# A change to a kernel

A Trainium2 kernel in raw Bass. Each change is traced through the code before it is run; then its result is given, and at the end why.

## The inputs

From the reference program:

~~~python
D_MODEL = 1024
BATCH = 1
SEQ = 128
DEPTH = 2
DEC_BATCH = 1
DEC_SEQ = 256
PAST_LEN = 128
GRID_W = 64
N_HEAD_A = 4
HD_A = 64
DV_A = 2 * HD_A
WIDTH_A = N_HEAD_A * DV_A
N_HEAD_B = 4
DK_B = 128
DV_B = 128
WIDTH_B = N_HEAD_B * DV_B
N_HEAD_C = 8
N_KV_C = 2
HD_C = 64
WIDTH_C = N_HEAD_C * HD_C
N_BRANCH = 3
D_FF = 2816
CHUNK = 64
Q_BLOCK = 128
ROPE_THETA = 10000.0
EPS = 1e-6
COL_SIZES = (
    N_HEAD_A * 2 * HD_A, N_HEAD_A * 2 * HD_A, WIDTH_A,
    N_HEAD_B * DK_B, WIDTH_B, N_HEAD_B * DK_B, N_HEAD_B * DK_B, WIDTH_B,
    WIDTH_C, N_KV_C * HD_C, N_KV_C * HD_C,
    N_BRANCH * D_MODEL,
)
COL_SPLITS = tuple(int(s) for s in np.cumsum(COL_SIZES)[:-1])
D_IN = int(sum(COL_SIZES))
kernel_name = 'hybrid_diffusion_prefix_trunk_step'
_drawn_inputs = setup_inputs
def setup_inputs(seed: int = 0) -> dict:
    key = jax.random.key(seed)
    ks = jax.random.split(key, 32)
    nrm = jax.random.normal
    f32 = jnp.float32
    d = D_MODEL
    return {
        'x_prompt': nrm(ks[0], (BATCH, SEQ, d), f32),
        'x_sample': nrm(ks[1], (DEC_BATCH, DEC_SEQ, d), f32),
        'c': nrm(ks[2], (DEC_BATCH, d), f32),
        'cache_a_k': nrm(ks[3], (DEC_BATCH, DEPTH, PAST_LEN, N_HEAD_A, 2 * HD_A), f32),
        'cache_a_v': nrm(ks[4], (DEC_BATCH, DEPTH, PAST_LEN, N_HEAD_A, DV_A), f32),
        'state_hgrn': nrm(ks[5], (DEC_BATCH, DEPTH, 2, N_HEAD_B, DK_B, DV_B), f32),
        'cache_c_k': nrm(ks[6], (DEC_BATCH, DEPTH, PAST_LEN, N_KV_C, HD_C), f32),
        'cache_c_v': nrm(ks[7], (DEC_BATCH, DEPTH, PAST_LEN, N_KV_C, HD_C), f32),
        'c_ctx': nrm(ks[8], (d,), f32),
        'ada_w': nrm(ks[9], (DEPTH, d, 9 * d), f32) * d ** -0.5,
        'ada_b': 0.02 * nrm(ks[10], (DEPTH, 9 * d), f32),
        'norm_pre': 1.0 + 0.05 * nrm(ks[11], (DEPTH, 3, d), f32),
        'norm_post': 1.0 + 0.05 * nrm(ks[12], (DEPTH, 3, d), f32),
        'ffn_gate': nrm(ks[13], (DEPTH, 2, d, D_FF), f32) * d ** -0.5,
        'ffn_up': nrm(ks[14], (DEPTH, 2, d, D_FF), f32) * d ** -0.5,
        'ffn_down': nrm(ks[15], (DEPTH, 2, D_FF, d), f32) * D_FF ** -0.5,
        'w_in': nrm(ks[16], (DEPTH, d, D_IN), f32) * d ** -0.5,
        'diff_lambda': 0.1 * nrm(ks[17], (DEPTH, 4, HD_A), f32),
        'diff_subln': 1.0 + 0.05 * nrm(ks[18], (DEPTH, DV_A), f32),
        'hgrn_lb': 0.5 * nrm(ks[19], (2, DEPTH, N_HEAD_B * DK_B), f32),
        'hgrn_gnorm': 1.0 + 0.05 * nrm(ks[20], (DEPTH, DV_B), f32),
        'gqa_qnorm': 1.0 + 0.05 * nrm(ks[21], (DEPTH, HD_C), f32),
        'gqa_knorm': 1.0 + 0.05 * nrm(ks[22], (DEPTH, HD_C), f32),
        'w_branch_a': nrm(ks[23], (DEPTH, WIDTH_A, d), f32) * WIDTH_A ** -0.5,
        'w_branch_b': nrm(ks[24], (DEPTH, WIDTH_B, d), f32) * WIDTH_B ** -0.5,
        'w_branch_c': nrm(ks[25], (DEPTH, WIDTH_C, d), f32) * WIDTH_C ** -0.5,
        'w_out': nrm(ks[26], (DEPTH, d, d), f32) * d ** -0.5,
    }
def setup_inputs(seed=0):
    import zlib
    import numpy as np
    out = dict(_drawn_inputs(seed))
    spreads = {}
    factors = {'state_hgrn': 8.0, 'gqa_qnorm': 8.0}
    for name, (base, spread) in spreads.items():
        noise = np.random.default_rng([zlib.crc32(name.encode()), seed]).standard_normal(out[name].shape)
        drawn = base * np.exp(spread * noise) if base else spread * noise
        out[name] = __import__('jax').numpy.asarray(drawn.astype(out[name].dtype))
    for name, factor in factors.items():
        out[name] = (out[name] * factor).astype(out[name].dtype)
    return out
~~~

## The kernel

This version passes the check below. Parts that the changes do not touch are left out, as marked.

~~~python
from collections import namedtuple
from contextlib import ExitStack
import math
import numpy as np
import concourse.bass as bass
from concourse import mybir
D, SEQ, LAT, DEPTH, PAST = 1024, 128, 256, 2, 128
T = SEQ + LAT
NB = T // 128
KT = D // 128
FF = 2816
FT = FF // 128
HA, HB, HC, KVC = 4, 4, 8, 2
# ... lines 14 to 26 left out
C_ID, C_ONE, C_HEAD, C_SWAP, C_LAM, C_DUP, C_COS, C_SIN, C_N = 0, 128, 256, 384, 512, 516, 772, 1028, 1284
Unit = namedtuple("Unit", "kind nk width src dest k0 first last rhs tag n raw raw_turn split split_turn")
class Seen:
    def __init__(self):
        self.n = {}
    def start(self, key, value):
        self.n[key] = value
# ... lines 34 to 36 left out
    def value(self, key, back=0):
        return self.n.get(key, 0) - back
def build(nc, io, out):
# ... lines 40 to 48 left out
    hold, _ = at("hold", [128, 6, 1024], f32, o)
    h_hi, o = at("h_hi", [128, KT, T], f32r, o)
    h_lo, o = at("h_lo", [128, KT, T], f32r, o)
# ... lines 52 to 54 left out
    R = o
    act_hi, o = at("act_hi", [128, FT, T], f32r, R)
    act_lo, R_END = at("act_lo", [128, FT, T], f32r, o)
    x_out, _ = at("x_out", [128, NB, D], f32, R)
# ... lines 59 to 66 left out
    hold_b, _ = at("hold_b", [128, 3, 1024], f32, R + FT * T * 4)
    hold_a, _ = at("hold_a", [128, 4, 1024], f32, R + 4 * T * 4)
# ... lines 69 to 73 left out
    S_IN = R + P_TILES * T * 4
# ... lines 75 to 84 left out
    hold_sq, _ = at("hold_sq", [128, 3, 1024], f32, o - KT * T * 4)
# ... lines 86 to 122 left out
    c_sq, _ = at("c_sq", [128, 5, T], f32, S_IN)
# ... lines 124 to 141 left out
    k_sum, _ = at("k_sum", [128, HB * T], f32, W1)
    scan_b, _ = at("scan_b", [128, HB * T], f32, S_IN)
# ... lines 144 to 155 left out
    con, o = at("con", [128, C_N], f32, o)
# ... lines 157 to 191 left out
    ident, ones = con[:, C_ID:C_ID + 128], con[:, C_ONE:C_ONE + 128]
    head_ones, swap = con[:, C_HEAD:C_HEAD + 128], con[:, C_SWAP:C_SWAP + 128]
    with ExitStack() as ctx:
# ... lines 195 to 200 left out
        MOD = [Ab, S7]
# ... lines 202 to 210 left out
        names = ("const_in table_in mask_in rows_in lam_in_s lam_ready x_in xs_in rows_turned vec_ready c_ready c_zero x_turned x_copied x_ready "
                 "x_sq_ready y_sq_ready g_made c_made y_added c_added first_copied parts_ready x_sum_made cross_ready mg_factor_made spread_ready r_ready sum_ready root_ready norm_ready hh_ready h_ready silu_ready act_ready "
                 "dve_step act_step half_done gate_ready gate_free gated_made mg_hi_ready ada_used ada_copied mod_taken "
# ... lines 214 to 220 left out
        S = {n: sem(n) for n in names}
# ... lines 222 to 245 left out
        def between(units, riders, first=0, rest=0):
            out_, n, r = units[:first], len(units) - first - rest, len(riders) // 2
            for j, u in enumerate(units[first:]):
# ... lines 249 to 251 left out
        def beside(units, riders, first=0, rest=0):
            out_, n = units[:first], len(units) - first - rest
            for j, u in enumerate(units[first:]):
# ... lines 255 to 258 left out
        def paired(units):
            return [units[0], units[2], units[1], units[3], *units[4:]]
# ... lines 261 to 309 left out
        for name, units in PHASES.items():
            for j, u in enumerate(units):
# ... lines 312 to 324 left out
                units[j] = u
# ... lines 326 to 331 left out
        for name, units in PHASES.items():
# ... lines 333 to 343 left out
            for j, at_ in zip(PLACE, behind):
                if j < len(units):
                    BEHIND.setdefault(at_, []).append((name, j))
            if len(units) == GAP:
# ... lines 348 to 373 left out
        W = [u for units in PHASES.values() for u in units if u.kind == "w"]
        MOD_READY, groups = {(0, 1): 1, (0, 0): 2}, 2
        for u in [u for units in PHASES.values() for u in units if u.kind == "ada" and u.last and u.raw >= 0]:
            groups += 1
            MOD_READY[sum(m == u.tag for _, m in MOD_READY), u.tag] = groups
        END = {name: max([u.n + 1 for u in units if u.kind == "w"], default=0) for name, units in PHASES.items()}
# ... lines 380 to 393 left out
        def _(sp):
# ... lines 395 to 407 left out
            sp.dma_start(con[:, 0:C_DUP], io["consts"][:, 0:C_DUP]).then_inc(S["const_in"], 16)
# ... lines 409 to 420 left out
            sp.dma_start(con[:, C_DUP:], io["consts"][:, C_DUP:]).then_inc(S["table_in"], 16)
# ... lines 422 to 428 left out
        def _(pool):
            seen = Seen()
            def lows(upto):
                for u in W[seen.value("low"):min(upto, len(W))]:
# ... lines 433 to 468 left out
        def _(pe):
            seen = Seen()
            seen.start("act_ready", 1)
            def rows_of(rhs, k):
                if rhs == "mg":
                    return mg[k][0][:, k % 4, :], mg[k][1][:, k % 4, :]
                hi, lo = {"h": (h_hi, h_lo), "act": (act_hi, act_lo)}[rhs] if rhs in ("h", "act") else br[rhs[1]]
# ... lines 476 to 502 left out
            def ada_unit(u):
                pe.wait_ge(loaded[u.raw], 16 * (u.raw_turn + 1 + (RAW <= u.raw < RAW + 16)))
                g = u.n // KT
                if u.first and g >= 2:
                    pe.wait_ge(S["ada_copied"], g - 1)
                w = raw_of(u).rearrange("p (t q c) -> p q t c", q=4, c=32)
                for q in range(4):
                    mm = nc.tensor.matmul(MOD[g % 2][32 * q:32 * q + 32, 0:256].rearrange("p (t c) -> p t c", c=32),
                                          c_col[:, u.k0, :], w[:, q, :, :], start=u.first, stop=u.last, tile_position=(0, 32 * q))
                mm.then_inc(S["ada_used"], 1)
                if u.last:
                    seen.next("group")
            def first_pair(p_):
# ... lines 516 to 519 left out
                        pe.wait_ge(S["first_copied"], 2 * p_ - m)
                    elif m == 0 and u.first:
                        pe.wait_ge(S["x_ready"], KT)
                    dst = (S7, Ab)[m][:, 64 * p_:64 * p_ + 64]
                    w = raw_of(u).rearrange("p (k t q c) -> p k q t c", k=4, t=2, q=4)
                    for k in range(4):
                        for q in range(4):
                            mm = nc.tensor.matmul(dst[32 * q:32 * q + 32, :].rearrange("p (t c) -> p t c", c=32),
                                                  c_col[:, u.k0 + k, :], w[:, k, q, :, :], start=u.first and k == 0,
                                                  stop=u.last and k == 3, tile_position=(0, 32 * q))
                    mm.then_inc(S["ada_used"], 1)
                if p_ == 3:
                    seen.next("group", 2)
            def stream(units, moving=None):
                units = list(units)
                if callable(moving):
                    head = [u for u in units if u.kind == "w"][:4]
                    moving(head)
                    units = [u for u in units if u not in head]
                    moving = None
                n = 0
                for u in units:
                    if u.kind == "ada":
                        ada_unit(u)
                        continue
                    if moving and n < len(moving) - 1:
                        pe.wait_ge(S[moving[0]], moving[1 + n])
                    n += 1
                    pe.wait_ge(lo_ready[u.split], u.split_turn + 1)
                    if u.first:
                        pe.wait_ge(x_free[u.dest], seen.next(("xf", u.dest)))
                    for m in range(2):
                        mm = product(X[u.dest][:, m, 0:T], u, m, u.k0, u.first, u.last)
                        if m == 0 and u.last and u.tag == ("y", 3):
                            mm.then_inc(S["half_done"], 1)
                    mm.then_inc(unit_done[u.split], 1)
            def by_tiles(head):
                def part(u, k):
                    if k % 4 == 0:
                        pe.wait_ge(lo_ready[u.split], u.split_turn + 1)
                        if u.first:
                            pe.wait_ge(x_free[u.dest], seen.next(("xf", u.dest)))
                    for m in range(2):
                        mm = product(X[u.dest][:, m, 0:T], u, m, u.k0, k == 0, k == KT - 1, (k % 4,))
                    if k % 4 == 3:
                        mm.then_inc(unit_done[u.split], 1)
                opening = not seen.value("group")
                if opening:
                    for p_ in range(4):
                        if p_ < 3:
                            first_pair(p_ + 1)
                        for k in (2 * p_, 2 * p_ + 1):
                            pe.wait_ge(S["h_ready"], seen.next("h_ready"))
                            part(head[k // 4 * 2], k)
                            part(head[k // 4 * 2 + 1], k)
                    return
                for k in range(4):
                    pe.wait_ge(S["h_ready"], seen.next("h_ready"))
                    part(head[0], k)
                    part(head[1], k)
                for k in range(4, KT):
                    pe.wait_ge(S["h_ready"], seen.next("h_ready"))
                    part(head[2], k)
                for k in range(4, KT):
                    part(head[3], k)
            def tokens(rows):
                return [rows[:, b * 128:b * 128 + 128] for b in range(NB)]
            def token_sums(dst, rows, start, stop):
                for b, r in enumerate(tokens(rows)):
                    mm = nc.tensor.matmul(dst[:, 0:NB], r, pick[:, NB - 1 - b:2 * NB - 1 - b], start=start and b == 0,
                                          stop=stop and b == NB - 1)
                return mm
            def spread(dst, col):
                for b in range(NB):
                    mm = nc.tensor.transpose(dst[:, b * 128:b * 128 + 128], col[:, b:b + 1].broadcast_to([128, 128]), ident)
                mm.then_inc(S["spread_ready"], 1)
            def y_sums():
                pe.wait_ge(S["y_sq_ready"], seen.next("y_sq_ready", KT))
                pe.wait_ge(S["y_added"], seen.next("y_added", 6))
                token_sums(S5, prod[:, 0, :], True, False)
# ... lines 600 to 616 stand in the diff
                    ada_unit(u)
                pe.wait_ge(S["r_ready"], seen.next("r_ready"))
                spread(SPREAD[1], r_t)
                for u in units[7:]:
                    ada_unit(u)
                return by_tiles
            def x_sums():
                for k in range(KT):
                    pe.wait_ge(S["x_sq_ready"], seen.next("x_sq_ready"))
                    mm = token_sums(S5, sq[:, k, :], k == 0, k == KT - 1)
                mm.then_inc(S["sum_ready"], 1)
                pe.wait_ge(S["r_ready"], seen.next("r_ready"))
                spread(SPREAD[0], r_t)
            def c_sum(t):
                if t == 0:
                    pe.wait_ge(S["c_sq_ready"], seen.next("c_sq_ready"))
                else:
                    pe.wait_ge(S["c_raw_ready"], 5 * L + t)
                nc.tensor.matmul(S6[:, 0:T], head_ones, c_sq[:, t, :], start=True, stop=True).then_inc(S["c_sum_ready"], 1)
            def a_sums(h0):
                if h0:
                    pe.wait_ge(S["a_ln_ready"], 2 * L + 1)
                for h, d in ((h0, X[1][:, 1, 0:T]), (h0 + 1, S6[:, 0:T])):
                    mm = nc.tensor.matmul(d, ones, a_sq[:, h, :], start=True, stop=True)
                mm.then_inc(S["o_sum_ready"], 1)
            def head_sums():
                pe.wait_ge(S["o_sq_ready"], seen.next("o_sq_ready"))
                for h in range(4):
                    mm = nc.tensor.matmul(X[h // 2][:, h % 2, 0:T], ones, o_sq[:, h, :], start=True, stop=True)
                mm.then_inc(S["o_sum_ready"], 1)
            def turn_tokens(tile0, dests):
                for b, d in dests:
                    for h in range(4):
                        mm = nc.tensor.transpose(d[:, h * 128:h * 128 + 128],
                                                 proj[:, tile0 + h, b * 128:b * 128 + 128], ident)
                return mm
            def swaps(tile0, tiles, xb):
                for t in range(tiles):
                    mm = nc.tensor.matmul(X[xb][:, t // 2, t % 2 * 256:t % 2 * 256 + 256], swap,
                                          proj[:, tile0 + t, SEQ:T], start=True, stop=True)
                mm.then_inc(S["swap_ready"], 1)
            def attention(kind):
                def keys(h, b, c):
                    q = slice(64 * c, 64 * c + 64)
                    if kind == "a":
                        return [(0, proj[q, AK + h, 0:SEQ])] if b == 0 else \
                            [(0, ctx_kT[q, h, :]), (PAST, proj[q, AK + h, SEQ:T])]
                    kd = c_kd[q, h // 2, :]
                    return [(0, kd[:, PAST:PAST + SEQ])] if b == 0 else [(0, kd[:, 0:PAST]), (PAST, kd[:, PAST + SEQ:])]
                def score(n):
                    h, b = STEPS[n]
                    if n >= 2:
                        pe.wait_ge(S["turned_copied"], copied + n - 1)
                    for c in range(2):
                        for at_, k in keys(h, b, c):
                            mm = nc.tensor.matmul(X[n % 2][:, c, at_:at_ + k.shape[-1]],
                                                  proj[64 * c:64 * c + 64, (AQ if kind == "a" else CQ) + h,
                                                       b * 128:b * 128 + 128], k, start=True, stop=True)
                    mm.then_inc(S["scores_ready"], 1)
                def turn(n):
                    h, b = STEPS[n]
                    pe.wait_ge(S["comb_ready"], seen.next("comb_ready"))
                    for c in range(1 if kind == "a" else 2):
                        for kb in range(len(keys_of(b))):
                            src = comb[:, kb * 128:kb * 128 + 128] if kind == "a" else \
                                p[n % 2][:, c, kb * 128:kb * 128 + 128]
                            mm = nc.tensor.transpose(X[n % 2][:, c, kb * 128:kb * 128 + 128], src, ident)
                    mm.then_inc(S["turned_ready"], 1)
                def mix(n):
                    h, b = STEPS[n]
                    pe.wait_ge(S["turned_copied"], seen.next("turned_copied"))
                    if n >= 1:
                        pe.wait_ge(S["out_taken"], seen.next("out_taken"))
                    kbs = keys_of(b)
                    for c in range(1 if kind == "a" else 2):
                        for j, kb in enumerate(kbs):
                            if kind == "a":
                                v = ctx_v[:, h * 128:h * 128 + 128] if kb == 3 else v_nat[:, kb, h * 128:h * 128 + 128]
                            else:
                                v = c_vd[:, h // 2, kb, :, :].rearrange("p a c -> p (a c)")
# ... lines 697 to 699 left out
                copied = seen.value("turned_copied")
# ... lines 701 to 718 left out
            def recurrence():
                evicted("p", CQ - 1)
                turn_tokens(BI, [(0, X[0][:, 0, :]), (1, X[0][:, 1, :]), (2, X[1][:, 0, :])]).then_inc(S["nat_ready"], 1)
                pe.wait_ge(S["out_taken"], seen.value("out_taken"))
# ... lines 723 to 744 left out
                pe.wait_ge(S["lev_taken"], seen.value("lev_taken"))
                for d in range(2):
                    pe.wait_ge(S["k_dec_ready"], seen.next("k_dec_ready"))
                    for n in range(8):
                        mm = nc.tensor.transpose(X[0][:, n // 4, n % 4 * 128:n % 4 * 128 + 128],
                                                 k_st[:, n // 2, n % 2 * 128:n % 2 * 128 + 128], ident)
# ... lines 751 to 776 left out
            def mixer():
                pe.wait_ge(S["proj_ready"], seen.next("proj_ready", 6))
                pe.wait_ge(S["table_in"], 16)
                pe.wait_ge(S["ada_copied"], seen.value("group"))
# ... lines 781 to 784 left out
                for h in range(HA):
                    mm = nc.tensor.transpose(S6[:, h * 128:h * 128 + 128], ctx_k[:, h * 128:h * 128 + 128], ident)
# ... lines 787 to 797 left out
                pe.wait_ge(S["out_taken"], seen.value("out_taken"))
                swaps(CQ, 4, 0)
                pe.wait_ge(S["ctx_c_in"], seen.next("ctx_c_in", 32))
                nc.tensor.transpose(X[1][:, 0, 256:384], ctx_ck[:, :], ident)
                swaps(CK, 1, 1)
                for b in range(NB):
                    nc.tensor.transpose(S5[:, b * 128:b * 128 + 128], proj[:, CV, b * 128:b * 128 + 128], ident)
                nc.tensor.transpose(S5[:, 384:512], proj[:, CK, 0:SEQ], ident).then_inc(S["nat_ready"], 1)
# ... lines 806 to 812 left out
                for g in range(KVC):
                    mm = nc.tensor.matmul(X[1][:, g, :], con[:, C_DUP + g * 128:C_DUP + g * 128 + 128], c_kT[:, :],
# ... lines 815 to 831 left out
            for l in range(DEPTH):
                nc.tensor.transpose(S5[:, l * V_ROWS:(l + 1) * V_ROWS], rows[0:V_ROWS, l, :], ident[0:V_ROWS, 0:V_ROWS])
            nc.tensor.transpose(S5[:, 2 * V_ROWS:2 * V_ROWS + M_ROWS], rows[0:M_ROWS, 2, :],
                                ident[0:M_ROWS, 0:M_ROWS]).then_inc(S["rows_turned"], 1)
            pe.wait_ge(S["x_in"], 16)
            for b in range(NB):
# ... lines 838 to 841 left out
                for k in range(KT):
                    bank = (S7, S5)[k // 4][:, :] if b == 2 else X[b][:, k // 4, :]
                    mm = nc.tensor.transpose(bank[:, k % 4 * 128:k % 4 * 128 + 128],
                                             x_rows[:, b, k * 128:k * 128 + 128], ident)
# ... lines 846 to 861 left out
            pe.wait_ge(S["ada_copied"], seen.value("group"))
# ... lines 863 to 865 left out
            for c in range(4):
                pe.wait_ge(S["x_ready"], KT + 2 * c + 2)
                for b in range(NB):
                    for k in (2 * c, 2 * c + 1):
                        mm = nc.tensor.transpose(banks[b][k // 4][:, k % 4 * 128:k % 4 * 128 + 128],
                                                 x[:, k, b * 128:b * 128 + 128], ident)
# ... lines 872 to 874 left out
        def _(act):
            seen = Seen()
            A = nc.scalar.activation
            def highs(upto):
                for u in W[seen.value("high"):min(upto, len(W))]:
# ... lines 880 to 884 left out
            def stream(units, output, behind=None):
                for u in units:
# ... lines 887 to 931 left out
            def gap(units, upto):
# ... lines 933 to 935 left out
                act.wait_ge(S["ada_used"], units[:9][-1].n + 1)
# ... lines 937 to 945 left out
            def h_highs(k0, k1):
                for k in range(k0, k1):
                    act.wait_ge(S["norm_ready"], seen.next("norm_ready"))
                    for g, (t0, t1) in enumerate(((0, SEQ), (SEQ, T))):
                        ins = A(h_hi[:, k, t0:t1], sq[:, k, t0:t1], ACT.Identity, bias=mB[:, k, g:g + 1])
# ... lines 951 to 955 left out
            def y_squares(halves_done, cross):
                def squared(u, k):
                    if 2 <= k < 7:
                        act.wait_ge(S["y_added"], 6 * seen.value("y_phases") + k - 1)
# ... lines 960 to 966 left out
                def gated_squared(k):
                    if cross:
                        act.wait_ge(S["g_made"], KT * seen.value("y_phases") + k + 1)
                        if 2 <= k < 7:
                            act.wait_ge(S["c_added"], 6 * seen.value("y_phases") + k - 1)
# ... lines 972 to 1003 left out
            def norm_of_c(n):
                if n == 2:
                    act.wait_ge(S["nat_copied"], seen.value("nat_copied"))
# ... lines 1007 to 1204 left out
        def _(dve):
# ... lines 1206 to 1215 left out
            def ada_take(u):
                g = u.n // KT
                dve.wait_ge(S["ada_used"], u.n + 1)
                V.transpose(ada_t[:, :], MOD[g % 2][:, 0:256]).then_inc(S["ada_copied"], 1)
                dve.wait_ge(S["ada_copied"], g + 1)
# ... lines 1221 to 1223 left out
            def stream(units, outputs, early=None, behind=("y", 3)):
                for u in units:
# ... lines 1226 to 1308 left out
            def first_pre():
# ... lines 1310 to 1333 left out
                dve.sem_inc(S["ada_copied"], 2)
                dve.sem_inc(S["mod_taken"], 2)
            def low(k):
                dve.wait_ge(S["hh_ready"], seen.next("hh_ready"))
                for g, (t0, t1) in GROUPS:
                    ins = V.scalar_tensor_tensor(h_lo[:, k, t0:t1], sq[:, k, t0:t1], mB[:, k, g:g + 1],
                                                 h_hi[:, k, t0:t1], ADD, SUB)
# ... lines 1341 to 1349 left out
            def joint(units):
# ... lines 1351 to 1367 left out
                dve.wait_ge(S["ada_used"], units[2].n + 1)
                for k in range(KT):
# ... lines 1370 to 1372 left out
                    if k == 1:
                        ada_take(units[7])
# ... lines 1375 to 1400 left out
            def y_out(cross):
                def with_x(u, k):
                    dve.wait_ge(S["g_made"], KT * seen.value("y_phases") + k + 1)
# ... lines 1404 to 1415 left out
                def square_added(k):
                    dve.wait_ge(S["y_sq_ready"], KT * seen.value("y_phases") + k + 1)
# ... lines 1418 to 1420 left out
                def gated_square_added(k):
                    if not cross:
                        return
                    dve.wait_ge(S["c_made"], KT * seen.value("y_phases") + k + 1)
# ... lines 1425 to 1454 left out
            def rope(tile0, tiles, xb):
# ... lines 1456 to 1462 left out
                V.tensor_tensor(tt, s, wide(con[:, C_SIN:C_SIN + LAT], tiles), MUL)
                step(V.tensor_tensor(uu, v, wide(con[:, C_COS:C_COS + LAT], tiles), MUL))
# ... lines 1465 to 1557 left out
            def recurrence():
# ... lines 1559 to 1569 left out
                V.tensor_tensor(blocks[:, 0:8, :], X[0][:, :, :].rearrange("p a (b c) -> p (a b) c", c=128),
                                wide(ident, 8), MUL)
                step(V.tensor_tensor(blocks[:, 8:12, :], X[1][:, 0, :].rearrange("p (b c) -> p b c", c=128),
                                     wide(ident, 4), MUL))
# ... lines 1574 to 1710 left out
            V.tensor_tensor(sub_g[:, :], misc[:, M_SUB:M_SUB + DEPTH], con[:, C_LAM + DEPTH:C_LAM + 2 * DEPTH], MUL)
# ... lines 1712 to 1733 left out
            def take_groups(units):
                for u in units:
                    if u.last:
                        ada_take(u)
            for L in range(DEPTH):
# ... lines 1739 to 1751 left out
                if L == 0:
                    dve.wait_ge(S["c_ready"], 2)
                    step(V.tensor_tensor(neg_lam[:, :], lam_s[:, :, 1], lam_s[:, :, 0], SUB))
                    step(V.tensor_tensor(neg_lam[:, :], neg_lam[:, :], con[:, C_LAM:C_LAM + DEPTH], SUB))
# ... lines 1756 to 1772 left out
def constants():
    con = np.zeros((128, C_N), np.float32)
    eye = np.eye(128, dtype=np.float32)
    con[:, C_ID:C_ID + 128] = eye
    con[:, C_ONE:C_ONE + 128] = 1.0
    i = np.arange(128)
    con[:, C_HEAD:C_HEAD + 128] = i[:, None] // 64 == i[None, :] // 64
    for m in range(128):
        if m % 32 < 16:
            con[m + 16, C_SWAP + m] = -1.0
        else:
            con[m - 16, C_SWAP + m] = 1.0
    for g in range(KVC):
        con[:, C_DUP + 128 * g:C_DUP + 128 * g + 128] = i[:, None] == 64 * g + i[None, :] % 64
# ... lines 1787 to 1789 left out
    con[:, C_COS:C_COS + LAT] = np.cos(ang)
    con[:, C_SIN:C_SIN + LAT] = np.sin(ang)
    for l in range(DEPTH):
        con[:, C_LAM + l] = LAM_INIT[l]
        con[:, C_LAM + DEPTH + l] = 1.0 - LAM_INIT[l]
# ... lines 1795 to 1799 left out
    return con, masks
# ... lines 1801 to 1827 left out
~~~

## The check

Each version is built for the chip and then run in the instruction-level simulator with its race detector on. The run must end, and the outputs must be finite and agree with the reference within bounds. A version can fail by a data race, a semaphore race, a deadlock, NaN or inf, wrong values, a read of memory that it has not written, or a refusal by the build. The simulator fills memory that was never written with NaN and refuses most reads of bytes that still belong to an earlier tile.

## Change 1, to the kernel above

~~~diff
--- before.py
+++ after.py
@@ -600,17 +600,28 @@
                 pe.wait_ge(S["parts_ready"], seen.next("parts_ready"))
                 token_sums(S5, silu[:, 0, :], False, True).then_inc(S["sum_ready"], 1)
             def gap(units):
+                idle_bank = MOD[(units[0].n // KT + 1) % 2]
+                def filler(n=4):
+                    for _ in range(n):
+                        nc.tensor.matmul(idle_bank[:, 256:512], h_lo[:, 0, 0:128], h_hi[:, 0, 0:256], start=True, stop=True)
+                pe.wait_ge(S["ada_copied"], seen.value("group"))
+                filler()
                 for u in units[:2]:
                     ada_unit(u)
                 y_sums()
+                filler()
                 pe.wait_ge(x_free[0], seen.value(("xf", 0)) + 1)
                 token_sums(X[0][:, 0, 0:NB], y_sum, True, False)
+                filler()
                 ada_unit(units[2])
                 pe.wait_ge(S["r_ready"], seen.next("r_ready"))
                 spread(SPREAD[0], r_t)
+                filler()
                 token_sums(X[0][:, 1, 0:NB], silu[:, 1, :], True, False)
+                filler()
                 pe.wait_ge(S["parts_ready"], seen.next("parts_ready"))
                 token_sums(X[0][:, 0, 0:NB], part, False, True)
+                filler()
                 pe.wait_ge(S["c_made"], seen.next("c_made", KT))
                 token_sums(X[0][:, 1, 0:NB], prod[:, 1, :], False, True).then_inc(S["cross_ready"], 1)
                 for u in units[3:7]:
~~~

### Trace

1. The diff has one hunk, in PE's `gap(units)`.
 - `idle_bank` names `MOD[(g + 1) % 2]`, which is Ab or S7.
 - `filler()` issues four matmuls into `idle_bank[:, 256:512]`, reading `h_lo[:, 0, 0:128]` and `h_hi[:, 0, 0:256]`.
 - A wait on `ada_copied` is added.
 - There are six filler calls: at the start, after `y_sums`, after the first X[0] sums, after `spread(SPREAD[0], r_t)`, after the `silu` sums and after the `part` sums.

2. Operands. K is 128, M is 128 and N is 256, and the output is 256 fp32 columns inside one 2 KiB bank. Both inputs are f32r in SBUF, and PE may write PSUM. The shapes close.

3. Does a filler hit the bank that the ada group uses? DVE's `ada_take(units[7])` and `g = u.n // KT` suggest that units 0..7 are one group. With g = units[0].n // KT even, the ada units write MOD[0] = Ab and the fillers write MOD[1] = S7. No filler follows `units[3:7]`, so units[7:] cannot meet one. `start=True` clears written bits in the idle bank only, and PE's matmuls complete in order.

4. Can the filler collide with DVE's `V.transpose(ada_t[:, :], MOD[g % 2][:, 0:256])` of the earlier group? The Trainium skill's PSUM page makes bank × quadrant the unit of collision, so columns 256:512 alone would not protect it. The new `pe.wait_ge(S["ada_copied"], seen.value("group"))` requires every finished group to be copied: with group = 2 it waits for 2. The increment sits on the transpose itself, which closes this.

5. Can that wait hang? The old unit wait asks for g - 1, the new one for g. At g = 2 the value 2 comes from `dve.sem_inc(S["ada_copied"], 2)`. For later groups, the place of the take in DVE's stream is left out. The printed lines show no cycle.

6. Is SPREAD one of the MOD banks? Its definition is left out. A spread writes columns 0:384 from an address that does not depend on group parity, while both MOD banks alternate as live accumulators. The lines show no conflict.

7. Who owns the bytes that the filler reads? The layout says:
 `hold, _ = at("hold", [128, 6, 1024], f32, o)`
 `h_hi, o = at("h_hi", [128, KT, T], f32r, o)`
 `h_lo, o = at("h_lo", [128, KT, T], f32r, o)`
 `hold` discards its end offset, so all three start from the same o. Per partition, h_hi is 8·384·4 = 12288 bytes, h_lo is 12288, and hold is 6·1024·4 = 24576. Hold covers exactly h_hi plus h_lo.
 The filler's h_hi bytes are o+0..o+1023, in hold slot 0. Its h_lo bytes are o+12288..o+12799, and 12288 / 4096 = 3, so they open hold slot 3.

8. What does hold carry, and when? One ada unit takes `raw_of(u)` with (t q c) = 8·4·32 = 1024 columns, the size of one hold slot. Beside `hold` there are `hold_a`, `hold_b` and `hold_sq`, all in 1024-column slots; hold's six and hold_sq's three make nine. ACT's gap has `act.wait_ge(S["ada_used"], units[:9][-1].n + 1)`, which fits a guard before the held weights are overwritten. So hold is evidently filled by DMA once the previous phase has finished with h, and it feeds the gap's units. The DMA issue lines and the slot map are left out.

9. Is the filler ordered with those DMAs? A held load is waited for on PE in `ada_unit`, by `pe.wait_ge(loaded[u.raw], ...)`. The first filler comes after only the `ada_copied` wait, before any unit of this gap. Units 0 and 1 have been waited for by the next filler, and unit 2 by the fourth. Hold has six slots, and units 3 to 8 are waited for only after the last filler. `ada_copied` says that DVE copied an earlier group from PSUM and says nothing of these loads.
 The DMA's own guard can cover only readers known before, the last h products. The fillers are new readers behind that guard. The DMA page of the Trainium skill says that data has landed only at the full completion count, so a load may be in flight while PE streams the same bytes.

10. Is the later overwrite of h by ACT and DVE ordered? It follows the norm, which follows `spread(SPREAD[1], r_t)`, issued behind every filler on PE. That side closes. The filler's result is never read, so wrong values do not follow from it, and finite weights give finite sums.

11. Weighing. The bank choice and the copy wait hold up. The aliased operands do not: the fillers read slots 0 and 3 of `hold`, and the first comes before any unit of this gap has waited on `loaded`. The race detector is forecast to report a data race in SBUF between a load and a filler. What remains uncertain is the slot map and issue point left out, and, more remotely, a cycle through the stricter wait.

Verdict before the run: it fails with a data race (chance of passing: 12 in 100).

### Result

The version read memory that it had not written, or went out of bounds.

~~~text
RuntimeError: Attempt to read data for sbuf tensor h_lo_52 (id: 9) accessed memory that's potentially conflicting with
  - hold_50 (line 47, 
~~~

## Trying a fix

Steps 7 to 9 found this fault: the filler's `h_lo[:, 0, 0:128]` lies in `hold` slot 3, hence the cut message's `h_lo_52` against `hold_50`. The `h_hi` operand lies in slot 0. A repair needs resident, loaded operands; `ones` and `con[:, 0:256]` replace both.

~~~diff
--- before.py
+++ after.py
@@ -604,5 +604,5 @@
                 def filler(n=4):
                     for _ in range(n):
-                        nc.tensor.matmul(idle_bank[:, 256:512], h_lo[:, 0, 0:128], h_hi[:, 0, 0:256], start=True, stop=True)
+                        nc.tensor.matmul(idle_bank[:, 256:512], ones, con[:, 0:256], start=True, stop=True)
                 pe.wait_ge(S["ada_copied"], seen.value("group"))
                 filler()
~~~

`ident` and `ones` come from the first constants load and PE uses them in later phases, so the fillers no longer read `hold`. Both operands are f32, K is 128 and the output still has 256 columns. The remaining risks are the stricter `ada_copied` wait, which may close a cycle in a later gap, and a left-out reader of `idle_bank`. The first gap's filler did start, so passing is more likely than not. Chance of passing: 70 in 100.

The patched version passed the check.

The run confirms the cure in the simulator; the patched version was not run on a chip. All six filler calls, their four matmuls each and the stricter `ada_copied` wait stay. Only the f32r operands are given up, for f32 ones.

"The first gap's filler did start" reads too much into the message, which names the tensors and no gap. With one run, the wait is shown harmless only beside the new operands. "Steps 7 to 9 found this fault" says too much: step 7 found the shared bytes, while steps 8 and 9 went on to a load taken as unordered, which the message does not name. Both operands were replaced at once, so the run does not show whether the `h_hi` read alone would have been refused. PE's wait for `const_in` is left out; `spread` reads `ident` in the same gap.

## Why change 1 failed

The rule that decides is the check's own: it "refuses most reads of bytes that still belong to an earlier tile", whether or not a wait orders the read. Before the change, `by_tiles` waited on `h_ready` ahead of its products, so h was read after it had been rewritten.

On a chip the filler's product is never read, so stale or half-landed operands would reach no output.

The trace in hindsight. Step 7 found the overlap and its byte ranges are right, but "all three start from the same o" is false: `h_hi, o = at(...)` advances `o`, so `h_lo` starts 12288 bytes later, as the step's own ranges have it.

Step 11 turned the overlap into a race: "The race detector is forecast to report a data race in SBUF". Ownership of the bytes was not weighed. The filler reads `h_lo` before `low(k)` rewrites it, and the refusal does not depend on a missing wait, so it ranks above a race, which needs the load and the read to be unordered and so rests on the DMA lines left out.

Step 4 says "The increment sits on the transpose itself", which is false for its own case: at group = 2 the count comes from `dve.sem_inc(S["ada_copied"], 2)`, as step 5 has it, and the lines before that one are left out. It holds for the groups that `ada_take` copies.

Step 8 inferred the DMA guard and the slot use. The message bears out that bytes of the `h_lo` operand belonged to `hold` at that read; the guard and the slot map stand in left-out lines and stay unconfirmed.

Step 6 closed SPREAD on parity with its definition left out. The patched version keeps the same bank and the same `ada_copied` wait, so no fault showed there in the simulator, nor the cycle that steps 5 and 11 left open.

To carry over. When an added instruction reads an existing buffer, check the allocation lines for another name on the same bytes and which name wrote them last at that point; the simulator refuses most reads under the stale name even where a wait orders them.
